# A change to a kernel

A Trainium2 kernel in raw Bass. Each change is traced through the code before it is run; then its result is given, and at the end why.

## The inputs

From the reference program:

~~~python
D_MODEL = 1024
BATCH = 1
SEQ = 512
DEPTH = 2
BLOCK_Q = 128
EPS = 1e-6
NEG_INF = -1e30
ROPE_THETA = 10000.0
MLA_HEADS = 8
MLA_Q_RANK = 256
MLA_KV_RANK = 128
MLA_NOPE = 64
MLA_ROPE = 32
MLA_QK = MLA_NOPE + MLA_ROPE
MLA_V = 64
SB_HEADS = 8
SB_DIM = 64
SB_WIDTH = SB_HEADS * SB_DIM
FOX_HEADS = 16
FOX_DIM = 64
FOX_WIDTH = FOX_HEADS * FOX_DIM
D_FF = ((8 * D_MODEL // 3 + 255) // 256) * 256
EVEN_IN = MLA_Q_RANK + MLA_KV_RANK + MLA_ROPE + 3 * SB_WIDTH
EVEN_OUT = MLA_HEADS * MLA_V + SB_WIDTH
ODD_IN = 3 * FOX_WIDTH + FOX_HEADS
ODD_OUT = FOX_WIDTH
DEPTH_2 = 1
N_MEM = 256
MLSTM_HEADS = 4
MLSTM_HEAD_DIM = D_MODEL // MLSTM_HEADS
MLSTM_DIM = MLSTM_HEADS * MLSTM_HEAD_DIM
MLSTM_CHUNK = 128
CONV_WIDTH = 4
SGU_GROUPS = 8
SGU_GROUP_DIM = D_MODEL // SGU_GROUPS
SGU_DIM = SGU_GROUPS * SGU_GROUP_DIM
SGU_CHUNK = 128
N_BRANCH = 2
IN_WIDTHS = (2 * MLSTM_DIM, MLSTM_DIM, MLSTM_DIM, MLSTM_HEADS, MLSTM_HEADS, SGU_DIM, SGU_DIM, N_BRANCH * D_MODEL)
def setup_inputs(seed=0):
    out = dict(first_inputs(seed))
    for name, value in second_inputs(seed + 1).items():
        if name != "x":
            out[name + "_2"] = value
    return out
def setup_inputs(seed=0):
    import zlib
    import numpy as np
    out = dict(_drawn_inputs(seed))
    spreads = {}
    factors = {'l0_mla_q_a_norm': 3.482,
     'l0_mla_q_norm': 2.677,
     'l0_mla_k_norm': 2.927,
     'norm_mix_g_2': 4.083,
     'b_gate_2': 8.0,
     'conv_b_2': 35.214,
     'mh_norm_g_2': 8.0,
     'sgu_norm_g_2': 5.923,
     'b_s_2': 5.2,
     'norm_x_g_2': 8.0,
     'norm_mem_g_2': 8.0,
     'norm_moe_g_2': 3.078,
     'b_rg_2': 29.988,
     'b_re_2': 19.912,
     'norm_f_g_2': 7.947}
    for name, (base, spread) in spreads.items():
        noise = np.random.default_rng([zlib.crc32(name.encode()), seed]).standard_normal(out[name].shape)
        drawn = base * np.exp(spread * noise) if base else spread * noise
        out[name] = __import__('jax').numpy.asarray(drawn.astype(out[name].dtype))
    for name, factor in factors.items():
        out[name] = (out[name] * factor).astype(out[name].dtype)
    return out
~~~

## The kernel

This version passes the check below. Parts that the changes do not touch are left out, as marked.

~~~python
from contextlib import ExitStack
import numpy as np
import concourse.bass as bass
from concourse import mybir
F32 = mybir.dt.float32
I32 = mybir.dt.int32
F32R = mybir.dt.float32r
U32 = mybir.dt.uint32
ALU = mybir.AluOpType
ACT = mybir.ActivationFunctionType
AX = mybir.AxisListType.X
P = 128
S = 512
NT = S // P
D = 1024
KD = D // P
# ... lines 17 to 42 left out
NE = 32
NGR = 4
EPG = NE // NGR
EF = 512
BL = 64
# ... lines 48 to 53 stand in the diff
class Pair:
    def __init__(self, high, low):
        self.h, self.l, self.high_f = high, low, high.bitcast(F32)
# ... lines 57 to 60 left out
        self.eng, self.sem, self.n = eng, sem, 0
    def mark(self, ins):
        self.n += 1
        ins.then_inc(self.sem, 1)
# ... lines 65 to 69 left out
def two_pi():
    c1 = 201.0 / 32.0
    c2 = float(np.round((2.0 * np.pi - c1) * 2.0**20) / 2.0**20)
    return c1, c2, float(np.float32(2.0 * np.pi - c1 - c2))
def kernel_body(nc, I, out):
# ... lines 75 to 79 left out
    def sem(name):
        return ctx.enter_context(nc.semaphore(name))
    with ctx:
# ... lines 83 to 95 left out
        eidx = sb("eidx", [P, NE])
# ... lines 97 to 112 left out
        ft = sb("ft", [1, 1 + NOVER + NE], I32)
# ... lines 114 to 146 left out
        ps = ctx.enter_context(nc.psum_tensor("ps", [P, NBANK, BANK], F32))
# ... lines 148 to 188 left out
        m_si, m_hb, m_tr, m_hh = sem("m_si"), sem("m_hb"), sem("m_tr"), sem("m_hh")
        m_o, m_ul = sem("m_o"), sem("m_ul")
        g_in = [sem(f"g_in{j}") for j in range(8)]
        g_use = sem("g_use")
        if on(7):
            obuf = nc.dram_tensor("expert_rows", [NROWS, D], F32, kind="Internal").ap()
# ... lines 195 to 245 left out
        def high(eng, p):
# ... lines 247 to 252 left out
            else:
                eng.activation(w.h, raw, ACT.Copy).then_inc(w_hi, 1)
        def low(dve, p):
            raw, _, w, _ = pieces[p]
            dve.wait_ge(w_hi, p + 1)
            dve.tensor_tensor(w.l, raw, w.high_f, ALU.subtract).then_inc(w_lo, 1)
        class Quarters:
# ... lines 260 to 269 left out
            def low(self, dve, p, q):
                raw, _, w, _ = pieces[p]
                dve.wait_ge(w_hi, p + 1)
                dve.tensor_tensor(w.l[:, q, :], raw[:, q, :], w.high_f[:, q, :],
                                  ALU.subtract).then_inc(*((w_lq, 1) if q < 3 else (w_lo, 1)))
# ... lines 275 to 307 left out
        class Groups:
            def __init__(self, n, who):
# ... lines 310 to 314 left out
                for g, k in enumerate(self.who):
                    base[k] += 1
                    self.freed.append((sems[k], base[k]))
# ... lines 318 to 332 left out
        class Norm:
# ... lines 334 to 341 left out
            def chunk_act(self, act, k):
# ... lines 343 to 346 left out
                act.activation(self.turned.h[:, k, :], xT[:, k, :], ACT.Copy, scale=self.g(k)).then_inc(n_hi, 1)
            def chunk_dve(self, dve, k):
# ... lines 349 to 354 left out
                dve.scalar_tensor_tensor(out=self.turned.l[:, k, :], in0=xT[:, k, :], scalar=self.g(k),
                                         in1=self.turned.high_f[:, k, :], op0=ALU.mult, op1=ALU.subtract).then_inc(n_lo, 1)
# ... lines 357 to 377 left out
            def row_pe(self, pe, gr, g):
                pe.wait_ge(n_dg, self.row0 + 1)
                pe.matmul(ps[:, gr.bank(g), :], ones[:, :], sq_row, start=True, stop=True).then_inc(n_bc, 1)
            def row_act(self, act, gr, g):
                act.wait_ge(n_bc, self.row0 + 1)
                act.activation(rxb, ps[:, gr.bank(g), :], ACT.Copy).then_inc(n_rxb, 1)
            def wait_col(self, eng):
                eng.wait_ge(n_rx, self.st0 + 1)
            def wait_row(self, eng):
                eng.wait_ge(n_rxb, self.row0 + 1)
# ... lines 388 to 408 left out
        class Thin(Cols):
# ... lines 410 to 417 left out
            def take_act(self, act, dst):
                self.ready(act, 0)
                act.activation(dst, self.src(0), ACT.Copy).then_inc(t_ev, 1)
# ... lines 421 to 430 left out
        def take_act(act, src, dst, scale=1.0):
            act.activation(dst, src, ACT.Copy, scale=scale).then_inc(ea, 1)
# ... lines 433 to 474 left out
        def out_stage(src, wts, gain, row=True, before=None, ready=None, low_at=A0 + 4096, low_rows=False):
# ... lines 476 to 485 left out
            def place(g):
# ... lines 487 to 502 left out
            def act(act, ch):
                for g in range(8):
# ... lines 505 to 509 left out
                    act.activation(oT[place(g)].h, ps[:, g, :].rearrange("p (k s) -> p k s", k=4),
                                   ACT.Copy).then_inc(ea, 1)
# ... lines 512 to 518 left out
            def dve(dve, ch):
                for g in range(8):
# ... lines 521 to 524 left out
                    dve.tensor_tensor(d.l, ps[:, g, :].rearrange("p (k s) -> p k s", k=4), d.high_f,
                                      ALU.subtract).then_inc(ev, 1)
# ... lines 527 to 571 left out
        def ffn(norm, before, wg, wu, wd, gain, row=True):
# ... lines 573 to 611 left out
            def act(act, ch):
                split.start(act)
                for j, (job, kind, f0) in enumerate(jobs):
# ... lines 615 to 617 left out
                    if kind == "up":
                        for q in range(2):
# ... lines 620 to 623 left out
                            act.activation(sil[:, f % 4, :], scaled[:, f % 2, 0, :], ACT.Silu).then_inc(mida, 1)
                        for q in range(2):
                            f = f0 + q
                            act.wait_ge(midv, sc0 + f + 1)
                            act.activation(gu[:, f - (last_f if f >= last_f else 0), :].h, sil[:, f % 4, :],
                                           ACT.Copy).then_inc(ea, 1)
# ... lines 630 to 634 left out
            def dve(dve, ch):
# ... lines 636 to 651 left out
                def rest(f):
                    dve.wait_ge(ea, hi0 + f + 1)
                    d = gu[:, f - (last_f if f >= last_f else 0), :]
                    dve.tensor_tensor(d.l, sil[:, f % 4, :], d.high_f, ALU.subtract).then_inc(ev, 2)
# ... lines 656 to 683 left out
        class Attention:
# ... lines 685 to 756 left out
            def act_preps(self, act, v):
                for n, (at, done, _, d, gain) in enumerate(self.preps):
                    if at == v:
# ... lines 760 to 762 left out
                        act.activation(d, ps[0:d.shape[0], self.prep_bank, :], ACT.Copy, scale=gain).then_inc(s_pre, 1)
            def act_copy(self, act, u):
                if 0 <= u < self.units:
# ... lines 766 to 769 left out
                    act.activation(self.PT[:, u % 2, 0:L], self.turned(u, 0, L), ACT.Copy).then_inc(s_pe, 1)
# ... lines 771 to 852 left out
        class Columns(Attention):
# ... lines 854 to 895 left out
            def act(self, act):
                for v in range(self.units + 6):
# ... lines 898 to 911 left out
                    if v >= 9 and i == 0:
                        act.wait_ge(s_o, self.o0 + NT * h + NT)
                        for src, d in self.gathered(h):
                            act.activation(d.h, src, ACT.Copy).then_inc(s_oh, 1)
            def dve(self, dve, ch):
                for v in range(self.units + 7):
# ... lines 918 to 933 left out
                    if v >= 10 and i == 0:
                        for n, (src, d) in enumerate(self.gathered(h)):
                            dve.wait_ge(s_oh, self.oh0 + self.tiles * h + n + 1)
                            dve.tensor_tensor(d.l, src, d.high_f, ALU.subtract).then_inc(s_ol, 1)
# ... lines 938 to 1070 left out
        if on(1):
# ... lines 1072 to 1146 left out
            def l0_act(act, ch):
# ... lines 1148 to 1150 left out
                for k in range(KD):
                    if k % 2:
                        act.wait_ge(tr, trx + k + 1)
                        act.activation(xT[:, k, :], ps[:, gx.bank(k), :], ACT.Copy).then_inc(ea, 1)
# ... lines 1155 to 1214 left out
            def l0_dve(dve, ch):
# ... lines 1216 to 1260 left out
                for j in range(3):
                    dve.wait_ge(h_hi, j + 1)
                    d = cqT[:, j, :]
                    dve.scalar_tensor_tensor(out=d.l, in0=ps[:, gr0.bank(RT + j), :],
                                             scalar=cols2[:, QA + j:QA + j + 1], in1=d.high_f, op0=ALU.mult,
                                             op1=ALU.subtract).then_inc(ev, 1)
# ... lines 1267 to 1384 left out
            def sb_copy(act, u):
                if 0 <= u < U0:
# ... lines 1387 to 1390 left out
                    act.activation(PT2[:, u % 2, 0:L], ps[:, 5, 0:L], ACT.Copy).then_inc(b_pe, 1)
# ... lines 1392 to 1399 left out
            def sb_less(dve, ch, u, scanned):
                if 0 <= u < U0:
                    p = Pb2[:, u % 4, 0:causal(u)]
                    ch.wait(scanned)
                    dve.tensor_tensor(p, sb_bank(u), p, ALU.subtract).then_inc(b_w, 1)
# ... lines 1405 to 1415 left out
            def drop_sums(po, u):
                if 0 <= u < U0:
                    dg = T1[:, u % 4, causal(u) - P:causal(u)]
                    po.wait_ge(b_sp, u + 1)
                    po.affine_select(out=dg, in_=dg, compare_op=ALU.is_gt, fill=0.0,
                                     base=0, pattern=[[-1, P]], channel_multiplier=1).then_inc(b_m1, 1)
            def drop_weights(po, u):
                if 0 <= u < U0:
                    dg = Pb2[:, u % 4, causal(u) - P:causal(u)]
                    po.wait_ge(b_w, u + 1)
                    po.affine_select(out=dg, in_=dg, compare_op=ALU.is_gt, fill=NEG,
# ... lines 1427 to 1476 left out
        def load_now(name, dst, src):
            s = sem(name)
            late.append((len(stages), dst, src, s))
            return s, 16
        zeroed = sem("zeroed")
        nothing = maskz[:, 0:256].rearrange("p (o c) -> p o c", o=1).to_broadcast([P, 4, 256])
# ... lines 1483 to 1489 stand in the diff
            FW = 65
            PAIR = 4 * NT * FW
# ... lines 1492 to 1529 left out
            def fp_act(act, ch):
                n = 0
                fsp.start(act)
                for job, R, j in qk_jobs:
# ... lines 1534 to 1536 left out
                    for t in range(NT):
# ... lines 1538 to 1541 left out
                        act.activation(head_rows(R, t, j), job.src(t).rearrange("p (a b c) -> p a b c", b=2, c=64),
                                       ACT.Copy, scale=rx[:, t:t + 1]).then_inc(ea, 1)
# ... lines 1544 to 1636 left out
        if on(5):
# ... lines 1638 to 1676 left out
            def mp_act(act, ch):
# ... lines 1678 to 1697 left out
                for c, job in enumerate(vj):
                    msp.before(act, 5 + c)
                    if c:
                        act.wait_ge(i_ct, 1)
                        act.activation(CTm[0:LH, :], ps[0:LH, rows_mix.bank(23), :], ACT.Copy).then_inc(i_ct, 1)
# ... lines 1703 to 1867 left out
            def mg_act(act, ch):
# ... lines 1869 to 1872 left out
                for j, (job, (_, kind, half, _)) in enumerate(zip(gj, spec)):
# ... lines 1874 to 1891 left out
                    if j == GB + 1:
                        for k in range(KD):
                            act.wait_ge(q_mt, k // 2 + 1)
                            act.activation(memT.h[:, k, :], bank2(MEM + k // 2)[:, NM * (k % 2):NM * (k % 2) + NM],
                                           ACT.Copy, scale=gains[:, 8 * G_MEM + k:8 * G_MEM + k + 1]).then_inc(q_mh, 1)
# ... lines 1897 to 2025 left out
        if on(6):
# ... lines 2027 to 2036 left out
            for c in range(2):
                jobs.append((Cols(gr, (0, 6)[c], low_x, S, [(kpc(wq[:, c * 512:c * 512 + 512]), 0)]),
                             cols_to(xq, c), 1.0, "col"))
            for c in range(2):
                jobs.append((Rows(gr, 10 + 2 * c, memT, MT, [(kpc(wkv[:, D + c * 512:D + c * 512 + 512]), 0)], 512),
# ... lines 2042 to 2059 left out
        if on(7):
            NR = 7
            EX = 28672
# ... lines 2063 to 2070 left out
            HS, US, HB = (at(EX, 8192 + 512 * i, 512) for i in range(3))
            pick = [at(EX, 9728 + P * i, P) for i in range(3)] + [at(RT0, 1792, P)]
            identR = at(EX, 9728, P, dt=F32R)
            OH0 = at(EX, 10112, NT, 4 * BL)
            OH = at(EX, 10112, NT, 4 * BL, dt=F32R)
            OB = [at(EX, 11136 + 512 * i, 512) for i in range(2)]
            HT = at(RT0, 0, 4, P)
            XB = at(RT0, 512, KD, BL)
            KEPT = [maskz[:, :], at(RT0, 512, 512)]
            eq = at(RT0, 1024, NT, P)
            OH1 = at(RT0, 1536, NT, BL, dt=F32R)
# ... lines 2082 to 2085 left out
            XT = [chunks_of(actT, i) for i in range(2)]
# ... lines 2087 to 2093 left out
            hits = early_work(944, NOVER, NE)
            T4 = early_work(1456, NT, NGR)
            GO = early_work(1472, NT, NGR)
            extra, before_e, shift, row0, limit, place, key, swap, moved, rank_of, tie, to_last, is_last = (
                early_work(1488 + NE * i, NE) for i in range(13))
            top, far = early_work(1904, 1), early_work(1912, 1)
            val = early_work(1920, 1 + NOVER + NE)
            first_rank = early_work(1968, NT, 4)
            rowi, in_last, t8 = st[:, 0:8], st[:, 8:16], st[:, 16:24]
# ... lines 2103 to 2106 left out
            split.w.append(rw)
            gt = Groups(8, "X")
            for g in range(8):
                gt.freed[g] = norm.freed if g == 1 else (None, 0)
            m_lt, m_lg, m_as, m_rk, m_e1, m_e2 = (sem(n) for n in ("m_lt", "m_lg", "m_as", "m_rk", "m_e1", "m_e2"))
            m_xt, m_id, m_sel, m_xn, m_done = (sem(n) for n in ("m_xt", "m_id", "m_sel", "m_xn", "m_done"))
# ... lines 2113 to 2119 stand in the diff
                return v.rearrange("p (a o) -> p a o", o=1).to_broadcast([P, v.shape[1], n])
            def first_of(dve, ch, oh, vals, m, n, tmpv):
                ch(dve.tensor_reduce(m, vals, AX, ALU.max))
                ch(dve.tensor_tensor(oh, vals, b3(m, n), ALU.is_equal))
# ... lines 2124 to 2126 left out
                ch(dve.tensor_tensor(oh, oh, b3(tmpv, n), ALU.is_equal))
            order = [(0, 0), (0, 1)]
            for n in range(LAST - 1):
                order += [(n + 1, 0), (n + 1, 1), (n, 2)]
            order += [(LAST - 1, 2), (LAST, 0), (LAST, 1), (LAST, 2)]
            for n in range(NB, NB + NOVER):
                order += [(n, j) for j in range(3)]
# ... lines 2134 to 2144 stand in the diff
            def loaded(pe, n, j):
                i = place_of[n, j]
                pe.wait_ge(w_raw[i % NR], 16 * (i // NR + 1))
# ... lines 2148 to 2182 left out
            def pair_of(p):
                return slice(2 * BL * p, 2 * BL * p + 2 * BL)
            def pair_pe(pe, p):
# ... lines 2186 to 2188 left out
                for half in range(2):
                    if p:
                        pe.wait_ge(m_fe, half + 1)
# ... lines 2192 to 2196 left out
            def pair_act(act, p):
                for half in range(2):
                    act.wait_ge(m_fs, 2 * p + half + 1)
                    act.activation(XT[0][:, 4 * half:4 * half + 4, pair_of(p)],
                                   ps[:, 2 + half, :].rearrange("p (k c) -> p k c", k=4), ACT.Copy).then_inc(m_fe, 1)
            def select(pe, s):
                g, b = divmod(s, 4)
                bank = 2 + s % 2
                if s < PAIR_STEPS + 2:
                    pe.wait_ge(m_fe, 4)
                else:
                    pe.wait_ge(m_xe, s - PAIR_STEPS - 1)
                if s >= ONE:
                    pe.wait_ge(m_o1, s - ONE + 1)
                    chunks_now, hot, width = range(KD), OH1, BL
                else:
                    pe.wait_ge(m_oh, g)
                    if s == PAIR_STEPS:
                        pe.wait_ge(m_nl, NT)
                    chunks_now, hot, width = range(2 * b, 2 * b + 2), OH, 4 * BL
# ... lines 2217 to 2222 left out
            def selected(act, s):
                g, b = divmod(s, 4)
# ... lines 2225 to 2231 stand in the diff
                else:
                    act.wait_ge(m_gu, NB + s - ONE - 1)
                    to = XV
                act.activation(to, ps[:, 2 + s % 2, :].rearrange("p (k c) -> p k c", k=to.shape[1]),
                               ACT.Copy).then_inc(m_xe, 1)
            def hot_rows(dve, ch, out, first_row, width, s0):
                ch(dve.tensor_scalar(near, rowi, 1.0 - first_row, None, ALU.add))
                wide = [P, NT, width]
                ch(dve.tensor_tensor(eq[:, :, 0:width],
                                     rank1[:, 0:width].rearrange("p (o s) -> p o s", o=1).to_broadcast(wide),
                                     near[:, 0:NT].rearrange("p (t o) -> p t o", o=1).to_broadcast(wide), ALU.is_equal))
                for t in range(NT):
                    m = dve.scalar_tensor_tensor(out=out[:, t, s0:s0 + width], in0=rank1[:, 0:width],
                                                 scalar=near[:, NT + t:NT + t + 1], in1=eq[:, t, 0:width],
                                                 op0=ALU.is_equal, op1=ALU.add)
# ... lines 2247 to 2249 left out
            def choose(dve, ch, g):
                if g == 1:
                    dve.wait_ge(m_fs, 4)
                else:
                    dve.wait_ge(m_sx, 4 * g - PAIR_STEPS)
                    dve.wait_ge(*((m_o1, 1) if g == 2 else (m_oh, g - 1)))
                ch(hot_rows(dve, ch, OH, 4 * g * BL, 2 * BL, 0))
                hot_rows(dve, ch, OH, (4 * g + 2) * BL, 2 * BL, 2 * BL).then_inc(m_oh, 1)
            def choose_one(dve, ch, s):
                if s == ONE:
                    dve.wait_ge(m_oh, 1)
                else:
                    dve.wait_ge(m_sx, s - PAIR_STEPS)
                    dve.wait_ge(*((m_oh, GROUPS - 1) if s == ONE + 1 else (m_o1, s - ONE)))
                hot_rows(dve, ch, OH1, (NE + s - ONE) * BL, BL, 0).then_inc(m_o1, 1)
            def router_act(act, ch):
                act.activation(identR[:, :], ident[:, :], ACT.Copy).then_inc(m_id, 1)
                act.wait_ge(mm, rw.m0 + 1)
                norm.wait_col(act)
                for t in range(NT):
                    act.wait_ge(m_xt, t + 1)
                    b = 2 + 2 * (t % 3)
                    act.activation(xn[:, t], ps[:, b:b + 2, :].rearrange("p b c -> p (b c)").rearrange(
                        "p (s k) -> p k s", k=KD), ACT.Copy, scale=rx[:, t:t + 1]).then_inc(m_xn, 1)
# ... lines 2274 to 2276 left out
            def router_dve(dve, ch):
                norm.sums_dve(dve, gt, 1)
# ... lines 2279 to 2287 stand in the diff
                dve.wait_ge(m_lg, 1)
                norm.wait_col(dve)
# ... lines 2290 to 2299 left out
                ch.mark(dve.tensor_tensor(T4, G, b3(gm_, NGR), ALU.subtract))
                ch(dve.tensor_scalar(GO, GO, 1.0, 1e30, ALU.subtract, ALU.mult))
# ... lines 2302 to 2311 left out
                dve.tensor_tensor(s1[:, 5, :], m2, m1, ALU.subtract).then_inc(m_e1, 1)
# ... lines 2313 to 2315 left out
                wide = [P, 4 * NT, BL]
                dve.tensor_tensor(OH0.rearrange("p t (b s) -> p (t b) s", s=BL),
                                  rank1[:, 0:BL].rearrange("p (o s) -> p o s", o=1).to_broadcast(wide),
                                  first_rank.rearrange("p t b -> p (t b)").rearrange("p (a o) -> p a o", o=1
                                                                                    ).to_broadcast(wide),
                                  ALU.is_equal).then_inc(m_sel, 1)
                cnt = ps[:, 0, P:P + NE]
                magic = 1.5 * 2.0 ** 23
                ch(dve.tensor_scalar(extra, cnt, 1.0 / BL, -1.0 / BL - 0.5 + 0.5 / BL, ALU.mult, ALU.add))
                ch(dve.tensor_scalar(extra, extra, magic, magic, ALU.add, ALU.max))
                ch.mark(dve.scalar_tensor_tensor(out=key, in0=extra, scalar=magic, in1=tie,
                                                 op0=ALU.subtract, op1=ALU.add))
                ch(dve.tensor_scalar(extra, extra, magic, None, ALU.subtract))
                ch(dve.scalar_tensor_tensor(out=key, in0=key, scalar=1.0, in1=rank_of, op0=ALU.min, op1=ALU.mult))
                ch(dve.tensor_reduce(top, key, AX, ALU.max))
                ch(dve.tensor_scalar(swap, key, top, None, ALU.is_equal))
                ch.mark(dve.tensor_tensor_reduce(moved, swap, to_last, 1.0, 0.0, ALU.mult, ALU.add, far))
                ch(dve.scalar_tensor_tensor(out=key, in0=extra, scalar=1.0, in1=swap, op0=ALU.min, op1=ALU.mult))
                ch.mark(dve.tensor_tensor(place, eidx[:, :], moved, ALU.add))
                ch(dve.tensor_tensor(extra, extra, key, ALU.subtract))
# ... lines 2336 to 2346 stand in the diff
                ch(dve.tensor_scalar(shift, shift, float(BL), float(NE * BL), ALU.mult, ALU.add))
                ch(dve.tensor_tensor(T1, T1, shift.rearrange("p (o e) -> p o e", o=1).to_broadcast([P, NT, NE]),
# ... lines 2349 to 2354 left out
                ch(dve.tensor_reduce(rowi, T32, AX, ALU.add))
# ... lines 2356 to 2362 left out
                wide = [1, NOVER, NE]
                ch.mark(dve.tensor_scalar(val[0:1, 0:1], before_e[0:1, NE - 1:NE], 1.0, None, ALU.add))
                ch.mark(dve.tensor_copy(val[0:1, 1 + NOVER:1 + NOVER + NE], place[0:1, :]))
                ch(dve.tensor_tensor(h1, before_e[0:1, :].rearrange("p (o c) -> p o c", o=1).to_broadcast(wide),
                                     rank1[0:1, 0:NOVER].rearrange("p (q o) -> p q o", o=1).to_broadcast(wide),
                                     ALU.is_lt))
                ch(dve.tensor_reduce(val[0:1, 1:1 + NOVER], h1, AX, ALU.add))
                ch(dve.tensor_scalar(val[0:1, 1:1 + NOVER], val[0:1, 1:1 + NOVER], NE - 1.0, None, ALU.min))
                dve.tensor_copy(ft[0:1, :], val[0:1, :]).then_inc(m_done, 1)
# ... lines 2372 to 2389 stand in the diff
                    loaded(pe, n, j)
# ... lines 2391 to 2432 stand in the diff
                    pe.wait_ge(m_hh, n)
                else:
                    pe.wait_ge(m_hz, 1)
                for j in range(4):
                    m = pe.transpose(ps[:, 1, j * P:j * P + P], HB.rearrange("p (s k) -> p k s", k=4)[:, j, :],
                                     ident[:, :])
                m.then_inc(m_tr, 1)
            def turned_copy(act, n):
# ... lines 2441 to 2484 stand in the diff
                for j in range(4):
                    m = pe.transpose(ps[:, 0, j * P:j * P + P], xT[:, 4 * c + j, t * P:t * P + P], ident[:, :])
                m.then_inc(y_tr, 1)
            def turned_back(act, i):
                t, c = divmod(i, 2)
                act.wait_ge(y_tr, i + 1)
                act.activation(xT[:, 4 * c:4 * c + 4, t * P:t * P + P],
                               ps[:, 0, :].rearrange("p (k s) -> p k s", k=4), ACT.Copy).then_inc(y_ev, 1)
            def last_rows(dve, ch):
# ... lines 2494 to 2503 stand in the diff
                ch(halves(gate_last))
                ch(dve.tensor_scalar(t8, rowi, -1.0, NROWS - 1.0, ALU.mult, ALU.add))
                ch(dve.tensor_tensor(t8, t8, in_last, ALU.mult))
                ch(dve.tensor_tensor(t8, t8, rowi, ALU.add))
                ch(dve.tensor_copy(rowg[:, :], t8))
                for t in range(NT):
                    m = dve.tensor_scalar(pick[t], ident[:, :], row_last[:, t:t + 1], None, ALU.mult)
                m.then_inc(m_lr, 1)
            def rows_to_all(pe):
                pe.wait_ge(m_lr, 1)
                pe.wait_ge(y_ev, 2 * NT)
                for t in range(NT):
                    m = pe.matmul(ps[:, 0, t * P:t * P + P], ones[:, :], pick[t], start=True, stop=True)
                m.then_inc(m_bc, 1)
            def picks(dve):
                dve.wait_ge(m_bc, 1)
                for t in range(NT):
                    m = dve.tensor_scalar(pick[t], ps[:, 0, t * P:t * P + P], slot_at, None, ALU.is_equal)
                m.then_inc(m_sl, 1)
            def over(eng, body):
                n_over = eng.value_load(ft[0:1, 0:1], min_val=0, max_val=NOVER + 1)
                with ExitStack() as nest:
                    for q in range(NOVER):
                        nest.enter_context(eng.If(n_over > q + 1))
                        body(q, NB + q)
# ... lines 2529 to 2531 left out
            def ex_pe(pe, ch):
                router_pe(pe)
                pair_pe(pe, 0)
                gate_up(pe, 0)
                for n in range(NB):
                    if n + 1 < LAST:
                        gate_up(pe, n + 1)
# ... lines 2539 to 2541 left out
                    for s in steps_at.get(n, ()):
                        select(pe, s)
                    if 0 <= n - BACK < 2 * NT:
                        turn_back(pe, n - BACK)
                    if n == BACK + 2 * NT:
# ... lines 2547 to 2560 stand in the diff
                pair_act(act, 0)
                for t in range(NT):
                    act.activation(XH[:, t], xn[:, t], ACT.Copy).then_inc(m_nh, 1)
                gated_act(act, 0)
                act.wait_ge(m_done, 1)
                for n in range(NB):
# ... lines 2567 to 2569 left out
                    for s in steps_at.get(n, ()):
                        selected(act, s)
                    if n + 1 < LAST:
                        gated_act(act, n + 1)
                    (store if n < LAST else keep)(act, n)
# ... lines 2575 to 2581 stand in the diff
                    turned_copy(act, n)
                    store(act, n)
                over(act, body)
            def ex_dve(dve, ch):
                router_dve(dve, ch)
                dve.memset(HB[BL:P, :], 0.0).then_inc(m_hz, 1)
                gated(dve, 0)
                for n in range(NB):
                    if n == 0:
                        dve.wait_ge(m_fs, 4)
                        for t in range(NT):
                            dve.wait_ge(m_nh, t + 1)
# ... lines 2594 to 2603 stand in the diff
                    if n == BACK + 2 * NT - 1:
                        last_rows(dve, ch)
                    if n == BACK + 2 * NT + 1:
                        picks(dve)
                dve.wait_ge(m_done, 1)
                def body(q, n):
                    choose_one(dve, ch, ONE + 1 + q)
# ... lines 2611 to 2625 left out
                v = ss[:, t:t + 1]
                ch(po.tensor_scalar(v, v, 1.0 / D, EPS, ALU.mult, ALU.add))
                po.tensor_tensor(v, v, nhalf[:, :], ALU.pow).then_inc(rsd, 1)
# ... lines 2629 to 2636 stand in the diff
                        po.indirect_dma_start(
                            out=gbuf[2 * t + k], out_offset=None, in_=obuf,
                            in_offset=bass.IndirectOffsetOnAxis(ap=rowg[:, k * NT + t:k * NT + t + 1], axis=0),
# ... lines 2640 to 2673 left out
                        act.wait_ge(ssd, ss5 + t)
                    act.activation(in_turn(fsq), tile_of(t), ACT.Square, accum_out=ss[:, t:t + 1]).then_inc(ssd, 1)
# ... lines 2676 to 2686 stand in the diff
        def run(eng, which, chain):
            ch = Chain(eng, chain)
# ... lines 2689 to 2700 left out
        @block.tensor
        def _(pe):
            run(pe, 0, phase)
        @block.scalar
        def _(act):
            run(act, 1, ach)
        @block.vector
        def _(dve):
            run(dve, 2, vch)
        @block.gpsimd
        def _(po):
            run(po, 3, pch)
        @block.sync
        def _(sp):
# ... lines 2715 to 2720 left out
            for c, (loads, kt, n, _) in enumerate(chunks):
# ... lines 2722 to 2733 left out
                if FIRST_ZERO <= c < FIRST_ZERO + len(blocks_to_zero):
                    if c == FIRST_ZERO:
                        sp.wait_ge(c_id, 1)
                    table, n = blocks_to_zero[c - FIRST_ZERO]
                    sp.dma_start(table[n * P:n * P + P, :].rearrange("p (a c) -> p a c", c=256),
                                 nothing).then_inc(zeroed, 16)
            assert len(chunks) >= FIRST_ZERO + len(blocks_to_zero)
            if on(7):
                def load(i, e):
                    n, j = order[i]
                    src = I[("w1_2", "w3_2", "w2_2")[j]][0, bass.ds(e, 1)].rearrange("o (p k) c -> p (o k) c", p=P)
                    if i >= NR:
                        last_n, kind = order[i - NR]
                        sp.wait_ge(m_dn if kind == 2 else m_gu, last_n + 1)
                    sp.dma_start(raw_matrix(n, j), src).then_inc(w_raw[i % NR], 16)
# ... lines 2749 to 2751 left out
                for i in range(3 * NB):
# ... lines 2753 to 2757 left out
                    if n not in at_turn:
                        if n_over is None:
                            sp.wait_ge(m_done, 1)
                            n_over = sp.value_load(ft[0:1, 0:1], min_val=0, max_val=NOVER + 1)
                        at_turn[n] = expert_of(sp, NOVER + n)
                    load(i, at_turn[n])
                with ExitStack() as nest:
                    for q in range(NOVER):
                        nest.enter_context(sp.If(n_over > q + 1))
                        e = expert_of(sp, q)
                        for j in range(3):
                            load(3 * (NB + q) + j, e)
# ... lines 2770 to 2797 left out
~~~

## The check

Each version is built for the chip and then run in the instruction-level simulator with its race detector on. The run must end, and the outputs must be finite and agree with the reference within bounds. A version can fail by a data race, a semaphore race, a deadlock, NaN or inf, wrong values, a read of memory that it has not written, or a refusal by the build. The simulator fills memory that was never written with NaN and refuses most reads of bytes that still belong to an earlier tile.

## Change 1, to the kernel above

~~~diff
--- before.py
+++ after.py
@@ -48,6 +48,7 @@
 NB = NE
 LAST = NE - 1
 FIXED = 4
+TWICE = 16
 NOVER = 15
 NROWS = 3200
 START, END = 1, 7
@@ -1483,7 +1484,7 @@
         FIRST_ZERO = 10
         blocks_to_zero = []
         if on(7):
-            blocks_to_zero = [(obuf, n) for n in range(LAST * BL // P, NROWS // P)]
+            blocks_to_zero = [(obuf, n) for n in range(NE * BL // P, NROWS // P)]
         if on(2):
             norm, split = ffn(norm, split, I["l0_w_gate"], I["l0_w_up"], I["l0_w_down"], G_A1, False)
         if on(3):
@@ -2113,7 +2114,7 @@
             y_tr, y_ev, m_lr, m_bc, m_sl = (sem(n) for n in ("y_tr", "y_ev", "m_lr", "m_bc", "m_sl"))
             m_fs, m_fe, m_nh, m_nl = (sem(n) for n in ("m_fs", "m_fe", "m_nh", "m_nl"))
             m_oh, m_sx, m_xe, m_o1 = (sem(n) for n in ("m_oh", "m_sx", "m_xe", "m_o1"))
-            m_gu, m_lgt, m_hz, m_dn = (sem(n) for n in ("m_gu", "m_lgt", "m_hz", "m_dn"))
+            m_gu, m_hz, m_dn = (sem(n) for n in ("m_gu", "m_hz", "m_dn"))
             m_st = [sem("m_st0"), sem("m_st1")]
             w_raw = w_moe + [sem(f"w_raw{i}") for i in range(NS, NR)]
             def b3(v, n):
@@ -2134,11 +2135,25 @@
             place_of = {m: i for i, m in enumerate(order)}
             PAIR_STEPS, GROUPS = 4, NE // 4
             ONE = PAIR_STEPS * GROUPS
-            steps_at = {1: [4, 5], 2: [6, 7], LAST - 3: [ONE]}
-            for n in range(3, ONE - 5):
-                steps_at[n] = [n + 5]
+            steps_at = {n: [] for n in range(NB)}
+            for s in range(PAIR_STEPS, ONE):
+                g = s // 4
+                n = s - 5 if g <= TWICE // 4 else s - 6
+                steps_at[max(n, {1: 1 + s % 4 // 2, TWICE // 4 + 1: TWICE - 1}.get(g, n))].append(s)
+            steps_at[TWICE + 6].append(ONE)
             def block_of(n):
-                return n if n < NB else n + 1
+                return n if n <= TWICE else n + 1
+            def turn_of(block):
+                return block if block <= TWICE else block - 1
+            o_after, st_after, st_done = [], [], [0, 0]
+            for n in range(NB + NOVER):
+                o_after.append((o_after[-1] if n else 0) + (2 if n in (TWICE, LAST) else 1))
+                for p in range(2):
+                    if n == TWICE:
+                        st_done[p] += 16
+                    elif n != LAST and n % 2 == p:
+                        st_done[p] += 32
+                st_after.append(tuple(st_done))
             def raw_matrix(n, j):
                 i = place_of[n, j]
                 return raws[i % NR].rearrange("p (k c) -> p k c", c=(EF, EF, D)[j])
@@ -2225,7 +2240,7 @@
                 act.wait_ge(m_sx, s - PAIR_STEPS + 1)
                 if s < ONE:
                     if g > 1 and b == 0:
-                        act.wait_ge(m_gu, 4 * g - 4)
+                        act.wait_ge(m_gu, turn_of(4 * g - 5) + 1)
                     to = XT[g % 2][:, 2 * b:2 * b + 2, :]
                 elif s == ONE:
                     to = XB
@@ -2279,9 +2294,9 @@
                 dve.wait_ge(mm, rw.m0 + 1)
                 dve.tensor_copy(LT[0:NGR + NE, :], ps[0:NGR + NE, 0, :]).then_inc(m_lt, 1)
                 ch.mark(dve.memset(As[:, NT, :], 0.0))
-                ch.mark(dve.tensor_scalar(tie, eidx[:, :], float(LAST), 1.0 / BL, ALU.is_equal, ALU.mult))
-                ch.mark(dve.tensor_scalar(is_last, eidx[:, :], float(LAST), -1.0, ALU.is_equal, ALU.mult))
-                ch.mark(dve.tensor_scalar(to_last, eidx[:, :], -1.0, float(LAST), ALU.mult, ALU.add))
+                ch.mark(dve.tensor_scalar(tie, eidx[:, :], float(TWICE), 1.0 / BL, ALU.is_equal, ALU.mult))
+                ch.mark(dve.tensor_scalar(is_last, eidx[:, :], float(TWICE), -1.0, ALU.is_equal, ALU.mult))
+                ch.mark(dve.tensor_scalar(to_last, eidx[:, :], -1.0, float(TWICE), ALU.mult, ALU.add))
                 ch(dve.tensor_scalar(rank_of, eidx[:, :], 1.0, None, ALU.add))
                 ch.mark(dve.scalar_tensor_tensor(out=rank_of, in0=eidx[:, :], scalar=FIXED - 0.5, in1=rank_of,
                                                  op0=ALU.is_gt, op1=ALU.mult))
@@ -2336,11 +2351,12 @@
                 ch.mark(dve.tensor_tensor_scan(before_e, ones[:, 0:NE], extra, 0.0, ALU.mult, ALU.add))
                 ch(dve.scalar_tensor_tensor(out=place, in0=is_last, scalar=far, in1=place, op0=ALU.mult, op1=ALU.add))
                 ch.mark(dve.tensor_scalar(limit, swap, float(BL), BL + 0.5, ALU.mult, ALU.add))
-                ch.mark(dve.tensor_scalar(row0, place, float(BL), -1.0, ALU.mult, ALU.add))
+                ch(dve.scalar_tensor_tensor(out=moved, in0=place, scalar=TWICE + 0.5, in1=place, op0=ALU.is_gt, op1=ALU.add))
+                ch.mark(dve.tensor_scalar(row0, moved, float(BL), -1.0, ALU.mult, ALU.add))
                 ch(dve.tensor_tensor(shift, before_e, extra, ALU.subtract))
                 ch.mark(dve.tensor_tensor(ROW, RK, row0.rearrange("p (o e) -> p o e", o=1).to_broadcast([P, NT, NE]),
                                           ALU.add))
-                ch(dve.tensor_tensor(shift, shift, place, ALU.subtract))
+                ch(dve.tensor_tensor(shift, shift, moved, ALU.subtract))
                 ch.mark(dve.tensor_tensor(T1, RK, limit.rearrange("p (o e) -> p o e", o=1).to_broadcast([P, NT, NE]),
                                           ALU.is_gt))
                 ch(dve.tensor_tensor(shift, shift, swap, ALU.subtract))
@@ -2372,18 +2388,24 @@
             def ex_po(po, ch):
                 norm.root_po(po)
             def gate_up(pe, n):
-                if n < 4:
-                    pe.wait_ge(m_fe, 2 * (n // 2) + 2)
+                block = block_of(n)
+                if block < 4:
+                    pe.wait_ge(m_fe, 2 * (block // 2) + 2)
                     x = XT[0]
-                elif n < NB:
-                    pe.wait_ge(m_xe, 4 * (n // 4))
-                    x = XT[n // 4 % 2]
+                elif block < NE:
+                    pe.wait_ge(m_xe, 4 * (block // 4))
+                    x = XT[block // 4 % 2]
+                elif n == LAST:
+                    pe.wait_ge(m_xe, ONE - PAIR_STEPS + 1)
+                    x = XB
                 else:
                     pe.wait_ge(m_xe, ONE - PAIR_STEPS + 2 + n - NB)
                     x = XV
-                s0 = n % 4 * BL if n < NB else 0
-                if n > LAST:
+                s0 = block % 4 * BL if block < NE else 0
+                if n == TWICE + 1 or n >= NB:
                     pe.wait_ge(m_hb, n)
+                elif n == TWICE:
+                    pe.wait_ge(m_si, n)
                 elif n > 1:
                     pe.wait_ge(m_si, n - 1)
                 for j in range(2):
@@ -2391,42 +2413,33 @@
                 w = [raw_matrix(n, j) for j in range(2)]
                 for k in range(KD):
                     for j in range(2):
-                        m = pe.matmul(ps[j * BL:j * BL + BL, 4 + n % 2, :], x[:, k, s0:s0 + BL], w[j][:, k, :],
-                                      start=(k == 0), stop=(k == KD - 1), tile_position=(0, j * BL))
+                        if n == TWICE:
+                            m = pe.matmul(ps[:, 4 + j, :], x[:, k, s0:s0 + 2 * BL], w[j][:, k, :],
+                                          start=(k == 0), stop=(k == KD - 1))
+                        else:
+                            m = pe.matmul(ps[j * BL:j * BL + BL, 4 + n % 2, :], x[:, k, s0:s0 + BL], w[j][:, k, :],
+                                          start=(k == 0), stop=(k == KD - 1), tile_position=(0, j * BL))
                 m.then_inc(m_gu, 1)
-            def gate_up_last(pe):
-                pe.wait_ge(m_xe, ONE - PAIR_STEPS + 1)
-                pe.wait_ge(m_si, LAST)
-                x = [XT[LAST // 4 % 2][:, :, LAST % 4 * BL:LAST % 4 * BL + BL], XB]
-                for j in range(2):
-                    loaded(pe, LAST, j)
-                    w = raw_matrix(LAST, j)
-                    for k in range(KD):
-                        for h in range(2):
-                            m = pe.matmul(ps[h * BL:h * BL + BL, 5 - j, :], x[h][:, k, :], w[:, k, :],
-                                          start=(k == 0), stop=(k == KD - 1), tile_position=(0, h * BL))
-                    m.then_inc((m_lgt, m_gu)[j], 1)
             def gated_act(act, n):
                 act.wait_ge(m_gu, n + 1)
                 if n:
                     act.wait_ge(m_hb, n)
+                if n == TWICE:
+                    act.activation(HS, ps[:, 4, :], ACT.Silu).then_inc(m_si, 1)
+                    return
                 act.activation(US[0:BL, :], ps[BL:P, 4 + n % 2, :], ACT.Copy).then_inc(m_ul, 1)
                 act.activation(HS[0:BL, :], ps[0:BL, 4 + n % 2, :], ACT.Silu).then_inc(m_si, 1)
-            def gated_act_last(act):
-                act.wait_ge(m_lgt, 1)
-                act.wait_ge(m_hb, LAST)
-                act.activation(HS, ps[:, 5, :], ACT.Silu).then_inc(m_si, 1)
             def gated(dve, n):
-                dve.wait_ge(m_ul, n + 1 if n < LAST else n)
+                if n != TWICE:
+                    dve.wait_ge(m_ul, n + 1 if n < TWICE else n)
                 dve.wait_ge(m_si, n + 1)
                 if n:
                     dve.wait_ge(m_tr, n)
-                dve.tensor_tensor(HB[0:BL, :], HS[0:BL, :], US[0:BL, :], ALU.mult).then_inc(m_hb, 1)
-            def gated_last(dve):
-                dve.wait_ge(m_si, NB)
-                dve.wait_ge(m_gu, NB)
-                dve.wait_ge(m_tr, LAST)
-                dve.tensor_tensor(HB, ps[:, 4, :], HS, ALU.mult).then_inc(m_hb, 1)
+                if n == TWICE:
+                    m = dve.tensor_tensor(HB, ps[:, 5, :], HS, ALU.mult)
+                else:
+                    m = dve.tensor_tensor(HB[0:BL, :], HS[0:BL, :], US[0:BL, :], ALU.mult)
+                m.then_inc(m_hb, 1)
             def turn(pe, n):
                 pe.wait_ge(m_hb, n + 1)
                 if n:
@@ -2441,44 +2454,51 @@
                 act.wait_ge(m_tr, n + 1)
                 if n:
                     act.wait_ge(m_dn, n)
-                r = slice(0, P if n == LAST else BL)
+                r = slice(0, P if n == TWICE else BL)
                 act.activation(HT[:, :, r], ps[:, 1, :].rearrange("p (k s) -> p k s", k=4)[:, :, r],
                                ACT.Copy).then_inc(m_hh, 1)
             def down(pe, n):
                 pe.wait_ge(m_hh, n + 1)
-                if n > 1:
-                    pe.wait_ge(m_o, n - 1 if n < LAST else max(n, NB + 1) if n > LAST else n)
+                if n in (TWICE, TWICE + 1):
+                    pe.wait_ge(m_o, o_after[n - 1])
+                elif n > 1:
+                    pe.wait_ge(m_o, o_after[n - 2])
                 loaded(pe, n, 2)
                 w = raw_matrix(n, 2)
                 for k in range(4):
                     for c in range(2):
                         v = w[:, k, c * 512:c * 512 + 512]
-                        if n == LAST:
+                        if n == TWICE:
                             m = pe.matmul(ps[:, 6 + c, :], HT[:, k, :], v, start=(k == 0), stop=(k == 3))
                         else:
                             m = pe.matmul(ps[c * BL:c * BL + BL, 6 + n % 2, :], HT[:, k, 0:BL], v,
                                           start=(k == 0), stop=(k == 3), tile_position=(0, c * BL))
                 m.then_inc(m_dn, 1)
-            def nth_store(n):
-                return n if n < LAST else n - 1
             def store(act, n):
-                i = nth_store(n)
+                p = n % 2
                 act.wait_ge(m_dn, n + 1)
-                if i > 1:
-                    act.wait_ge(m_st[i % 2], 32 * (i // 2))
-                act.activation(OB[i % 2], ps[:, 6 + n % 2, :], ACT.Copy).then_inc(m_o, 1)
-                act.wait_ge(m_o, n + 1 if n < LAST else n + 2)
+                if n == TWICE:
+                    for c in range(2):
+                        act.wait_ge(m_st[c], st_after[n - 1][c])
+                        act.activation(OB[c], ps[:, 6 + c, :], ACT.Copy).then_inc(m_o, 1)
+                    act.wait_ge(m_o, o_after[n])
+                    for c in range(2):
+                        act.dma_start(obuf[n * BL:n * BL + 2 * BL, c * 512:c * 512 + 512], OB[c]).then_inc(m_st[c], 16)
+                    return
+                if n > 1:
+                    act.wait_ge(m_st[p], st_after[n - 1][p])
+                act.activation(OB[p], ps[:, 6 + p, :], ACT.Copy).then_inc(m_o, 1)
+                act.wait_ge(m_o, o_after[n])
                 r = slice(block_of(n) * BL, block_of(n) * BL + BL)
                 for c in range(2):
-                    act.dma_start(obuf[r, c * 512:c * 512 + 512], OB[i % 2][c * BL:c * BL + BL, :]
-                                  ).then_inc(m_st[i % 2], 16)
+                    act.dma_start(obuf[r, c * 512:c * 512 + 512], OB[p][c * BL:c * BL + BL, :]).then_inc(m_st[p], 16)
             def stored(po, n):
-                i = nth_store(n)
-                po.wait_ge(m_st[i % 2], 32 * (i // 2 + 1))
+                for p in range(2):
+                    po.wait_ge(m_st[p], st_after[n][p])
             def keep(act, n):
                 act.wait_ge(m_dn, n + 1)
                 for h in range(2):
-                    act.activation(KEPT[h], ps[:, 6 + h, :], ACT.Copy).then_inc(m_o, 1)
+                    act.activation(KEPT[h][0:BL, :], ps[h * BL:h * BL + BL, 6 + n % 2, :], ACT.Copy).then_inc(m_o, 1)
             def turn_back(pe, i):
                 t, c = divmod(i, 2)
                 pe.wait_ge(*((y_ev, i) if i else (m_done, 1)))
@@ -2494,10 +2514,10 @@
                 def halves(out):
                     return dve.tensor_tensor(out, t8[:, 0:NT], t8[:, NT:2 * NT], ALU.add)
                 ch.mark(dve.tensor_reduce(slot_at, tri[:, :], AX, ALU.add))
-                ch(dve.tensor_scalar(t8, rowi, LAST * BL - 0.5, None, ALU.is_gt))
-                ch(dve.scalar_tensor_tensor(out=in_last, in0=rowi, scalar=LAST * BL + P - 0.5, in1=t8,
+                ch(dve.tensor_scalar(t8, rowi, NE * BL - 0.5, None, ALU.is_gt))
+                ch(dve.scalar_tensor_tensor(out=in_last, in0=rowi, scalar=NE * BL + BL - 0.5, in1=t8,
                                             op0=ALU.is_lt, op1=ALU.mult))
-                ch(dve.tensor_scalar(t8, rowi, -1.0, float(LAST * BL + P), ALU.mult, ALU.add))
+                ch(dve.tensor_scalar(t8, rowi, -1.0, float(NE * BL + P), ALU.mult, ALU.add))
                 ch(dve.tensor_tensor(t8, t8, in_last, ALU.mult))
                 ch(halves(row_last))
                 ch(dve.tensor_tensor(t8, rinv[:, 0:2 * NT], in_last, ALU.mult))
@@ -2547,14 +2567,14 @@
                         rows_to_all(pe)
                     down(pe, n)
                     if n + 1 == LAST:
-                        gate_up_last(pe)
+                        gate_up(pe, LAST)
                 pe.wait_ge(m_done, 1)
                 def body(q, n):
                     select(pe, ONE + 1 + q)
                     gate_up(pe, n)
                     turn(pe, n)
                     down(pe, n)
-                    pe.wait_ge(m_o, n + 2)
+                    pe.wait_ge(m_o, o_after[n])
                 over(pe, body)
             def ex_act(act, ch):
                 router_act(act, ch)
@@ -2575,7 +2595,7 @@
                     if 0 <= n - BACK < 2 * NT:
                         turned_back(act, n - BACK)
                     if n + 1 == LAST:
-                        gated_act_last(act)
+                        gated_act(act, LAST)
                 def body(q, n):
                     selected(act, ONE + 1 + q)
                     gated_act(act, n)
@@ -2594,10 +2614,8 @@
                             dve.tensor_tensor(XL[:, t], xn[:, t], XH[:, t].bitcast(F32), ALU.subtract).then_inc(m_nl, 1)
                         choose(dve, ch, 1)
                         choose_one(dve, ch, ONE)
-                    if n + 1 < LAST:
+                    if n + 1 < NB:
                         gated(dve, n + 1)
-                    if n + 1 == LAST:
-                        gated_last(dve)
                     for s in steps_at.get(n, ()):
                         if s % 4 == 3 and s + 1 < ONE:
                             choose(dve, ch, s // 4 + 1)
@@ -2629,8 +2647,7 @@
             def fin_po(po, ch):
                 po.wait_ge(m_done, 1)
                 over(po, lambda q, n: stored(po, n))
-                for n in (LAST - 2, LAST - 1):
-                    stored(po, n)
+                stored(po, LAST - 1)
                 po.wait_ge(m_lr, 1)
                 for t in range(NT):
                     for k in range(2):
@@ -2676,11 +2693,11 @@
             last_x = (xsd, u5)
             last_stage = len(stages)
             def fin_pe(pe, ch):
-                pe.wait_ge(m_o, NB + 1)
+                pe.wait_ge(m_o, o_after[LAST])
                 pe.wait_ge(m_sl, 1)
                 for t in range(NT):
                     for c in range(2):
-                        m = pe.matmul(ps[:, 2 * t + c, :], pick[t], KEPT[c], start=True, stop=True)
+                        m = pe.matmul(ps[:, 2 * t + c, :], pick[t][0:BL, :], KEPT[c][0:BL, :], start=True, stop=True)
                     m.then_inc(tr, 1)
             stage(fin_pe, fin_act, fin_dve, fin_po)
         block = ctx.enter_context(nc.Block())
~~~

### Trace

1. The hunks, in order:
- `TWICE = 16` is new; NE = NB = 32, LAST = 31.
- The zeroed rows of `obuf` now start at 2048 instead of 1984.
- Semaphore `m_lgt` goes.
- `steps_at`, `block_of`, `turn_of`, `o_after`, `st_after` are rebuilt; they drive `m_xe`, `m_sx`, `m_o`, `m_st`.
- `selected` waits on `m_gu` through `turn_of`.
- Router constants `tie`, `is_last`, `to_last` use 16; `moved` is rewritten and feeds `row0` and `shift`.
- `gate_up` handles turn 16 (banks 4 and 5, 128 rows) and LAST (XB); `gate_up_last`, `gated_act_last`, `gated_last` go.
- `gated_act`, `gated`, `turned_copy`, `down`, `store`, `stored`, `keep` follow (HS, US, HB, HT, banks 4 to 7, OB, KEPT).
- `last_rows` uses row 2048; the calls in ex_pe, ex_act, ex_dve, fin_po and fin_pe change, and KEPT is read on 64 partitions.

2. Turn 16, up side. Can `gate_up(16)` overwrite banks still being read? It runs in PE iteration 15 and waits `m_si >= 16`, which is the silu of turn 15, the last ACT reader of bank 5. Bank 4 was last read for turn 14, earlier on the same FIFO. `gate_up(17)` writes bank 5 and waits `m_hb >= 17`, the multiply that reads `ps[:, 5, :]`. `gate_up(18)` writes bank 4 and waits `m_si >= 17`, the silu of turn 16. Those waits close the banks.

3. Counts on `m_ul`. Turn 16 adds none, so after turn 17 the count is 16 + 1 = 17. `gated(17)` waits for n = 17, which matches. At turn 16 the wait is skipped and `m_si >= 17` follows `m_gu >= 17`, covering both banks.

4. HB and HT. After turn 16, HB[64:128] holds live values. Later turns transpose all 128 rows, but `r = slice(0, P if n == TWICE else BL)` copies only 64 columns, so the stale half is dropped. The memset gives a finite start.

5. Down side. `o_after[15]` = 16 and `o_after[16]` = 18. `down(16)` waits 16 and `down(17)` and `down(18)` wait 18, so banks 6 and 7 have been copied out. For stores, `st_after[15]` = (256, 256) and `st_after[16]` = (272, 272). `store(16)` waits 256 on each, every earlier increment on that semaphore; `store(17)` waits 272 on `m_st[1]`. Full totals are waited for, as the Trainium skill's DMA page requires (partial counts show nothing). Rows 1024 to 1151 are blocks 16 and 17, and `block_of(17)` is 18, so stores are disjoint.

6. The step schedule, by hand. `PAIR_STEPS, GROUPS = 4, NE // 4` gives GROUPS = 8 and `ONE` = 32. `TWICE // 4` = 4.
- g = 1: steps 4, 5 at turn 1; 6, 7 at turn 2.
- g = 2 to 4: step s at s - 5, so 8 at 3 and 19 at 14.
- g = 5: step 20 has n = 14, lifted to `TWICE - 1` = 15; 21 at 15, 22 at 16, 23 at 17.
- g = 6: 24 at 18 up to 27 at 21.
- g = 7: 28 at 22, 29 at 23, 30 at 24, 31 at 25.
Then `steps_at[TWICE + 6].append(ONE)` puts step 32 at turn 22, so `steps_at[22]` = [28, 32].

7. Are the earlier steps satisfiable? `gate_up(16)` in iteration 15 wants `m_xe >= 16`, steps 4 to 19, all issued by iteration 14. `gate_up(19)`, block 20, wants 20, through step 23 at 17, and runs in iteration 18. `gate_up(23)`, block 24, wants 24, through step 27 at 21, and runs at 22. In `selected(24)`, `turn_of(19) + 1` = 19 means `gate_up(18)`, issued in PE iteration 17. `choose(7)` follows step 27 in DVE iteration 21, in time for `select(28)`. No stall up to there.

8. Step 32 inside turn 22. Does its wait tolerate coming before 29 to 31? `select(32)` takes the else branch: `pe.wait_ge(m_xe, s - PAIR_STEPS - 1)`, which is `m_xe >= 27`. Each `selected` adds one with `.then_inc(m_xe, 1)`, and other waits agree on that rate: `4 * (block // 4)` and `ONE - PAIR_STEPS + 1` = 29 for XB. Steps done before it are 4 to 28, so `m_xe` tops out at 25. Steps 29, 30 and 31 are issued by PE only in iterations 23 to 25, behind this wait on the same queue.

9. Can ACT supply the missing two by itself? In iteration 22 it runs `selected(28)`, giving 25, then `selected(32)`, which waits `m_sx >= 32 - 4 + 1` = 29. The matching rate is one per select, so `m_sx` is 25 with `select(32)` blocked. ACT therefore stops before `gated_act(23)`; `gated(23)` on DVE waits `m_si >= 24` and stops too. PE waits for ACT and ACT for PE: a closed cycle. The m_sx increment itself is in an omitted line, but the PE wait suffices without it, since ACT cannot run steps 29 to 31 before its iteration 23, and ahead of that `store(22)` waits for `down(22)`, which is behind `select(32)` on PE.

10. Does the former code explain the expected order? It had steps 8 to 31 at turns 3 to 26 and `ONE` at turn 28, so step 32 came last. Here the order is 28, 32, 29, and the loops `for s in steps_at.get(n, ())` on PE and ACT follow the list as it stands. Nothing printed sorts it.

11. Remaining places. `moved` adds 1 to `place` above 16, consistent with `block_of`. `row0` keeps its -1 term, and `shift` uses the same `moved`; expert 16's overflow block sits at row 17 * 64. `pick[t][0:BL, :]` and KEPT[0:64] share 64 partitions, and `keep(31)` writes them from bank 7 in two halves. The partition shift in `KEPT[1][0:BL]` from ps[64:128] has the form the US copy already uses. All of that is beyond the stall or harmless to it.

12. Weighing. The turn-16 bank, row and store accounting holds by steps 2 to 5. The certain fault is step 32 at turn 22 with a need of 27 against an attainable 25, independent of timing. The forecast is that the run stops there, with PE and ACT waiting on each other.

Verdict before the run: it deadlocks (chance of passing: 3 in 100).

### Result

The version deadlocked.

~~~text
DeadlockException: Deadlock detected!
simulate(): machine quiescent with 6 timeline(s) still parked — deadlock:
  Core 0: PE waits for ACT, ACT waits for PE.
  The program has branches, so an instruction said to be still to come may never run.
  Core 0: PE is stuck at I-11836 (EventSemaphore, just before kernel.py:2235): m_xe (Sem240) is 25 and must be >= 27. ACT I-17053 (Activation, kernel.py:2250) would add 1, but ACT is stuck at it; 18 more instructions would add to it.
  Core 0: ACT is stuck at I-17053 (Activation, kernel.py:2250): m_sx (Sem239) is 25 and must be >= 29. PE I-11900 (Matmult, kernel.py:2235) would add 1, but comes 64 instructions after I-11836, where PE is stuck; 18 more instructions would add to it.
  Core 0: SP is stuck at I-23267 (FusedRegOps, just before kernel.py:2765): m_dn (Sem244) is 22 and must be >= 23. PE I-11911 (Matmult, kernel.py:2474) would add 1, but comes 73 instructions after I-11836, where PE is stuck; 24 more instructions would add to it.
  Core 0: DVE is stuck at I-21250 (EventSemaphore, just before kernel.py:2441): m_ul (Sem204) is 22 and must be >= 23. ACT I-17056 (Activation, kernel.py:2430) would add 1, but comes 2 instructions after I-17053, where ACT is stuck; 23 more instructions would add to it.
  Core 0: PL is stuck at I-22019 (EventSemaphore, just before kernel.py:2654): m_st0 (Sem245) is 336 and must be >= 496. ACT I-17062 (DMACopy, kernel.py:2494) would add 16, but comes 6 instructions after I-17053, where ACT is stuck; 25 more instructions would add to it.
~~~

## Trying a fix

Step 8 found it: `select(32)` in turn 22 asks `m_xe` for 27 while steps 4 to 28 give 25; the PE line of the message shows both, and the ACT line shows step 9's 25 against 29 on `m_sx`. Step `ONE` must follow 31; turn `LAST - 3`, as before the change, supplies that.

~~~diff
--- before.py
+++ after.py
@@ -2141,5 +2141,5 @@
                 n = s - 5 if g <= TWICE // 4 else s - 6
                 steps_at[max(n, {1: 1 + s % 4 // 2, TWICE // 4 + 1: TWICE - 1}.get(g, n))].append(s)
-            steps_at[TWICE + 6].append(ONE)
+            steps_at[LAST - 3].append(ONE)
             def block_of(n):
                 return n if n <= TWICE else n + 1
~~~

Steps 28 to 31 now run in turns 22 to 25 and step 32 in turn 28, so `m_xe` can reach 27 before `select(32)` and 29 before `gate_up(LAST)` in iteration 30. XB is filled in the same turn as in the passing kernel. The counts of turn 16, the overflow turns and the stores also add up. What remains is a layout or wait in left-out lines that the early deadlock hid. Chance of passing: 87 in 100.

The patched version passed the check.

The run confirms that moving step 32 behind step 31 closes the stall, and the patched version passes the check; it was not run on a chip. The patch cures the fault and keeps all the rest of the change, giving up only the earlier turn for `ONE`. Turns 26 and 27 also lie behind step 31 and would keep the order. No run tested the change's other hunks alone.

## Why change 1 failed

The deciding rule comes from the code: a counting wait must be reachable in the program order of each queue, and waits computed from the step number assume that steps are issued in numeric order. Before the change step 31 stood at turn 26 and `ONE` at turn 28, so that order held. The Trainium skill's page on hangs lists unsatisfiable semaphore waits as a cause of kernel hangs, so a chip would hang too; that was not run.

The trace in hindsight. The forecast was right, by the real cause. Step 8 decided it, and step 9 supplied the ACT side.

Step 9 has one false detail: "`gated(23)` on DVE waits `m_si >= 24` and stops too". `gated(23)` first waits `m_ul` for 23, and DVE is stuck there at 22, before the `m_si` wait.

Step 9 took the `m_sx` increment from a left-out line; the message confirms a count of 25. Step 1 has a false number: the zeroed rows of `obuf` did not start at 1984 before the change. `LAST * BL // P` is 15, and `table[n * P:n * P + P, :]` makes that row 1920; the new start, 2048, is right. Step 11's "expert 16's overflow block" is loose: by `limit` the second block belongs to the expert that `swap` marks, which `place` moves to 16. Neither slip bears on the stall. The trace named no second fault. Step 11's row arithmetic is not tested by the stalled run; the patched version, which differs from it only in the turn of step 32, passed the check with it.

To carry over. When a change moves entries of an issue schedule whose waits are computed from the step number, list every step's turn and check that no step precedes a lower-numbered one on the queues that issue them.
